# A change to a kernel

A Trainium2 kernel in raw Bass. Each change is traced through the code before it is run; then its result is given, and at the end why.

## The inputs

From the reference program:

~~~python
D_MODEL = 1024
BATCH = 1
SEQ = 1024
DEPTH = 2
DEC_BATCH = 8
DEC_SEQ = 1
PAST_LEN = 4096
PAGE_SIZE = 128
N_MIXERS = 2
N_CONV_LAYERS = (DEPTH + 1) // 2
N_ATTN_LAYERS = DEPTH // 2
CONV_WIDTH = 3
N_HEADS = 8
QK_NOPE_DIM = 128
QK_ROPE_DIM = 64
V_HEAD_DIM = 128
Q_LORA_RANK = 384
KV_LORA_RANK = 256
D_FF = 2816
ROPE_THETA = 10000.0
RMS_EPS = 1e-6
Q_BLOCK = 128
N_MOD = 6
ATTN_SCALE = (QK_NOPE_DIM + QK_ROPE_DIM) ** -0.5
kernel_name = 'hybrid_shortconv_mla_convffn_step'
~~~

The reference program's inputs, by name, type and shape:

~~~text
x_prompt: float32 [1, 1024, 1024]
x_sample: float32 [8, 1, 1024]
cache_kv_latent: float32 [1, 320, 128, 256]
cache_k_rope: float32 [1, 320, 128, 64]
state_mixconv: float32 [1, 8, 2, 1024]
state_ffnconv: float32 [2, 8, 2, 2816]
page_table: int32 [8, 32]
c_prompt: float32 [1, 1024]
c_sample: float32 [8, 1024]
mod_w: float32 [2, 1024, 6144]
mod_b: float32 [2, 6144]
norm_mix_pre: float32 [2, 1024]
norm_mix_post: float32 [2, 1024]
norm_ffn_pre: float32 [2, 1024]
norm_ffn_post: float32 [2, 1024]
sc_w_in: float32 [1, 1024, 3072]
sc_conv_w: float32 [1, 3, 1024]
sc_w_out: float32 [1, 1024, 1024]
mla_w_qa: float32 [1, 1024, 384]
mla_qa_norm: float32 [1, 384]
mla_w_qb: float32 [1, 384, 1536]
mla_w_kva: float32 [1, 1024, 320]
mla_kv_norm: float32 [1, 256]
mla_w_kvb: float32 [1, 256, 2048]
mla_w_o: float32 [1, 1024, 1024]
ffn_w_in: float32 [2, 1024, 5632]
ffn_conv_w: float32 [2, 3, 2816]
ffn_conv_b: float32 [2, 2816]
ffn_w_out: float32 [2, 2816, 1024]
~~~

## The kernel

This version passes the check below. Parts that the changes do not touch are left out, as marked.

~~~python
from contextlib import ExitStack, contextmanager
import numpy as np
import concourse.bass as bass
from concourse import mybir
F32 = mybir.dt.float32
F32R = mybir.dt.float32r
BF16 = mybir.dt.bfloat16
I32 = mybir.dt.int32
ALU = mybir.AluOpType
ACT = mybir.ActivationFunctionType
AX = mybir.AxisListType
P = 128
D = 1024
KD = D // P
TP = 1024
NS = 8
T = TP + NS
KT_TOK = TP // P
F = 2816
KF = F // P
UC, NU = T // 3, 3
PL = TP - (NU - 1) * UC
RB = UC // 4
H = 8
DN, DR, DV = 128, 64, 128
# ... lines 26 to 31 left out
SCALE = float(DN + DR) ** -0.5
NEG = -1e30
# ... lines 34 to 40 stand in the diff
class Block:
    def __init__(self, slot, done, before, kt, loads):
        self.slot, self.done, self.before, self.kt, self.loads = slot, done, before, kt, loads
def block_plan():
    last, loads = [0] * 9, [0] * 9
    blocks, first = [], {}
    def add(stage, slots, kts, dmas=None):
# ... lines 48 to 53 left out
    after = [4, 5] + [n % 5 for n in range(2 * KF - 2 + NU * KD * len(PARTS22))]
# ... lines 55 to 64 left out
class Tally:
# ... lines 66 to 72 left out
    def add(self, k=1):
        self.n += k
def wait(eng, sem, value):
    if isinstance(value, int) and value <= 0:
        return
    eng.wait_ge(sem, value)
# ... lines 79 to 89 left out
def build(nc, ins, outs):
# ... lines 91 to 99 left out
        at = room[0]
# ... lines 101 to 103 left out
    def at(name, shape, off, dt=F32):
        assert name not in names
        names.add(name)
        return nc.alloc_sbuf_tensor_at(name, shape, dt, offset=off, align_bytes=8)
    T4, U4 = T * 4, UC * 4
    WB = KD * P * 4
    A_H = arena(2 * KD * T4)
    A_U = arena(38528)
    A_W = arena(4 * 2 * WB)
    A_A = arena(2 * KF * U4)
    A_C = arena(11136)
    A_S = arena(2752)
    assert room[0] <= nc.sbuf_usable_end, (room[0], nc.sbuf_usable_end)
    A_M, A_MW, A_MA = A_U, A_U + KD * T4, A_U + KD * T4 + 9 * WB
    xT = at("xT", [P, KD, T], A_U)
    h_hi = at("h_hi", [P, KD, T], A_H, F32R)
    h_lo = at("h_lo", [P, KD, T], A_H + KD * T4, F32R)
# ... lines 121 to 124 left out
    w_lo = [at(f"w_lo{i}", [P, KD, P], o, F32R) for i, o in enumerate(slots_at)]
    w_hi = [at(f"w_hi{i}", [P, KD, P], o + WB, F32R) for i, o in enumerate(slots_at)]
# ... lines 127 to 132 left out
    xc = at("xc", [P, KD, UC], A_U)
    o_sb = at("o_sb", [P, KD, UC], A_U + KD * U4)
    off = A_U + 2 * KD * U4 + 2 * WB
# ... lines 136 to 141 left out
        off = c0[0]
# ... lines 143 to 145 left out
    modv = small("modv", [P, 2 * MODS * KD, MLANES])
# ... lines 147 to 154 left out
    ss_x = at("ss_x", [P, UC], A_S + U4)
# ... lines 156 to 160 left out
    csT = small("csT", [P, KD, MLANES])
    VA, VB = vec[:, 0, :], vec[:, 1, :]
    v_modb, v_scw, v_qan, v_kvn = VA[:, 0:96], VA[:, 96:120], VA[:, 120:123], VA[:, 123:125]
    v_norm = VB[:, 0:64]
# ... lines 165 to 176 stand in the diff
    mix_in = at("mix_in", [2 * NS, D], off); off += D * 4
    ffn_in = at("ffn_in", [2 * NS, 2, F], off); off += 2 * F * 4
    csil = at("csil", [MLANES, D], off); off += D * 4
    ptmp = at("ptmp", [P, KF, NS], off); off += 1024
    assert off <= A_A + 2 * KF * U4
    off = A_U
    a_sb = at("a_sb", [P, 2 + T], off); off += (2 + T) * 4 + 24
    y_sb = at("y_sb", [P, T], off); off += T4
    g_sb = [at(f"g_sb{i}", [P, T], off + i * T4) for i in range(2)]; off += 2 * T4
# ... lines 186 to 192 stand in the diff
    qn_hi = at("qn_hi", [P, KQ, T], A_M + KQ * T4, F32R)
    sqm = [at(f"sqm{i}", [P, T], A_M + (2 * KQ + i) * T4) for i in range(2)]
    kvbV = at("kvbV", [P, KC, H, DV], A_M + 2 * KQ * T4)
    kno = at("kno", [P, H, TP], A_M)
    v_sb = at("v_sb", [P, H, KT_TOK, DV], A_H)
# ... lines 198 to 200 left out
    off = slots_at[1]
# ... lines 202 to 208 left out
    off = A_MW
# ... lines 210 to 221 left out
    off = A_A + KQ * H * (DN + DR) * 4
    assert A_A - A_MA + KQ * H * (DN + DR) * 4 + 3 * T4 <= H * T4
    rsm = at("rsm", [P, T], off)
    off = A_MA
# ... lines 226 to 235 left out
    off = A_S
# ... lines 237 to 255 left out
    off = A_MW + KC * KTB + KTB // 2
# ... lines 257 to 260 left out
    off = kT_at[1] + KC * KTB + KTB // 2
# ... lines 262 to 268 left out
    off = (off + 31) // 32 * 32
# ... lines 270 to 272 left out
    with ExitStack() as ctx:
        ps = ctx.enter_context(nc.psum_tensor("ps", [P, 8, 512], F32))
        def bank(b):
            return ps[:, b, :]
        def upset(s):
            return ps[:, 3 * s:3 * s + NU, 0:UC]
        rs, stat_b = ps[:, 2, 0:UC], ps[0:RB, 2, UC:UC + 4]
        def chunked(ap):
            return ap.rearrange("p (c n) -> p c n", c=NU)
        def sem(name):
            return ctx.enter_context(nc.semaphore(name))
        const_ready = sem("const_ready")
        vec_in, c_loaded, mix_loaded, ffn_loaded = sem("vec_in"), sem("c_loaded"), sem("mix_loaded"), sem("ffn_loaded")
        x_loaded, xs_loaded, state_out = [sem("x_loaded0"), sem("x_loaded1")], sem("xs_loaded"), sem("state_out")
        csil_ready = sem("csil_ready")
# ... lines 288 to 294 stand in the diff
        a_e, mul_done, conv_done, act_done = sem("a_e"), sem("mul_done"), sem("conv_done"), sem("act_done")
# ... lines 296 to 300 left out
        so_added, sx_ready, sx_added = sem("so_added"), sem("sx_ready"), sem("sx_added")
        stat_ready, var_ready, root_ready = sem("stat_ready"), sem("var_ready"), sem("root_ready")
# ... lines 303 to 308 stand in the diff
        qc_mm, m1_e = sem("qc_mm"), sem("m1_e")
# ... lines 310 to 346 left out
        def up_cols(c):
            return slice(c * UC, (c + 1) * UC)
        def ring(j):
            return bank(3 + j % 5)
        def kt_part(m, j):
            if j < 8:
                return kT[m % 2][j // 4][:, (j % 4) * 512:(j % 4 + 1) * 512]
# ... lines 354 to 372 stand in the diff
        AL0 = {"so": 0, "d0": 2, "op": 8, "d1": 11}
# ... lines 374 to 427 left out
        def _(sp):
            def load(n, src):
                k = blocks[n]
                wait(sp, w_done, k.before)
                sp.dma_start(w_raw[k.slot][:, 0:k.kt, :], src).then_inc(raw_ready[k.slot], 16)
            def vrows(t, r0, src):
# ... lines 434 to 445 stand in the diff
            sp.dma_start(c_in[1:MLANES, :], c_sample).then_inc(c_loaded, 16)
            for z in range(2):
# ... lines 448 to 454 stand in the diff
            vrows(0, 120, qa_norm.rearrange("l (m p) -> (l m) p", p=P))
            vrows(0, 123, kv_norm.rearrange("l (m p) -> (l m) p", p=P))
            for n, v in enumerate((n_mix_pre, n_mix_post, n_ffn_pre, n_ffn_post)):
                vrows(1, 16 * n, v.rearrange("l (m p) -> (l m) p", p=P))
            vrows(1, 64, ffn_conv_b.rearrange("l (m p) -> (l m) p", p=P))
            for l in range(2):
# ... lines 461 to 469 stand in the diff
                if d % 2 == 0:
                    for m in range(KD):
                        load(n + m, src[:, :, m * P:(m + 1) * P])
# ... lines 473 to 484 left out
            for f in range(KD):
# ... lines 486 to 500 stand in the diff
            for m in range(KC):
                load(n1 + m, block_cols(w_kva, m * P))
            src = w_kva.rearrange("(k p) m -> p k m", p=P)
            k = blocks[n1 + 2]
            wait(sp, w_done, k.before)
            for half in range(2):
                sp.dma_start(w_raw[k.slot][:, :, half * DR:(half + 1) * DR], src[:, :, KR:KR + DR]
                             ).then_inc(raw_ready[k.slot], 16)
            load(n1 + 3, block_cols(w_qa, 0))
            sp.wait_ge(h_ready, 3 * NU)
            sp.dma_start(wq_raw[:].rearrange("p k h n -> p k (h n)"), w_qb.rearrange("(k p) m -> p k m", p=P)
                         ).then_inc(wq_in, 16)
            for g in range(2):
                sp.dma_start(tabC[g * DR:(g + 1) * DR, :], rope_tab[0:DR, :]).then_inc(tab_in, 16)
                sp.dma_start(tabS[g * DR:g * DR + DR // 2, :], rope_tab[DR + DR // 2:P, :]).then_inc(tab_in, 16)
                sp.dma_start(tabS[g * DR + DR // 2:(g + 1) * DR, :], rope_tab[DR:DR + DR // 2, :]).then_inc(tab_in, 16)
# ... lines 517 to 519 left out
            sp.wait_ge(qn_r, NU)
            for k in range(KC):
                sp.dma_start(kvbV[:, k], kvb_src[:, k, :, DN:DN + DV]).then_inc(kvv_in, 16)
            sp.wait_ge(nope_mm, NU * H)
            for k in range(KC):
                sp.dma_start(kvbK[:, k], kvb_src[:, k, :, 0:DN]).then_inc(kvk_in, 16)
# ... lines 526 to 542 left out
        def _(pool):
# ... lines 544 to 575 left out
            def load_act(d, i):
                c, k0, k1 = groups_of(d)[i]
# ... lines 578 to 583 left out
            def load_x(d, c):
                pool.dma_start(xc[:], x_d[c]).then_inc(xc_in, 16)
            def store_x(d, c):
                pool.wait_ge(x_new, 24 * d + KD * (c + 1))
                pool.dma_start(x_d[c], xc[:]).then_inc(x_out, 16)
            def down_moves(d):
                if d == 1 or d == 3:
                    k = down_block(d, 0, KD - 1, 0)
                    pool.wait_ge(w_done, k.done)
                    load_act(d, 2)
                    k = down_block(d, 0, KD - 1, 2)
                    pool.wait_ge(w_done, k.done)
# ... lines 596 to 600 left out
                pool.wait_ge(h_ready, NU * (d + 1) + 1)
                load_x(d, 1)
                if d == 1:
                    k = down_block(d, 1, KD - 1, 1)
                    pool.wait_ge(w_done, k.done)
                    load_act(d, 5)
                store_x(d, 1)
                pool.wait_ge(h_ready, NU * (d + 1) + 2)
                load_x(d, 2)
# ... lines 610 to 615 stand in the diff
            load_act(0, 0)
            load_act(0, 1)
            store_tail(D, mix_p, mix_s[:, 1, :], 2)
# ... lines 619 to 672 left out
            for c in range(NU):
                for t0, n in y_tiles(c):
                    pool.wait_ge(yt_ea, yt + 1)
                    pool.wait_ge(yt_ed, yt + 1)
                    dst = y_sample if t0 == PL and c == NU - 1 else y_prompt[c * UC + t0:c * UC + t0 + n, :]
# ... lines 678 to 681 left out
                    if yt == 3:
                        k = down_block(3, 1, KD - 1, 1)
                        pool.wait_ge(w_done, k.done)
# ... lines 685 to 692 left out
        def _(act):
            split = [0]
            def hi_to(n):
                while split[0] <= min(n, len(blocks) - 1):
                    k = blocks[split[0]]
                    act.wait_ge(raw_ready[k.slot], k.loads)
                    act.activation(w_hi[k.slot][:, 0:k.kt, :], w_raw[k.slot][:, 0:k.kt, :], ACT.Copy
                                   ).then_inc(hi_ready, 1)
                    split[0] += 1
# ... lines 702 to 704 left out
            for t in range(KT_TOK + 1):
                w = P if t < KT_TOK else NS
                act.wait_ge(xt_t, 2 * t + 1)
                act.activation(xT[:, 0:4, t * P:t * P + w], bank(3 + 2 * t % 3).rearrange("p (k t) -> p k t", k=4)[:, :, 0:w],
# ... lines 709 to 715 stand in the diff
            def square_x(j, m, src, tiles):
                wait(act, x_new, KD * j + m + 1 - KD * NU if j >= NU else 0)
                wait(act, sx_added, 7 * j + max(1, m - 2) if m >= 2 else 7 * j - 1 + m)
                act.activation(tiles[m % 2][:], src[:, m, :], ACT.Square).then_inc(sx_ready, 1)
            def h_round(j, m, u, b):
                c = j % NU
                act.wait_ge(u_ready, KD * j + m + 1)
# ... lines 723 to 727 left out
            def mod(l, kind):
                return modv[:, (l * MODS + kind) * KD:(l * MODS + kind + 1) * KD, :]
            act.preload_act_table(ACT.Sqrt)
            act.wait_ge(xt_ea, KT_TOK + 1)
            act.wait_ge(xt_ed, KT_TOK + 1)
            for c in range(NU):
                for m in range(KD):
# ... lines 735 to 742 stand in the diff
            def out_tile(d, c, m):
# ... lines 744 to 754 left out
                wait(act, so_added, k + max(1, m - 2) if m >= 2 else k - 1 + m)
# ... lines 756 to 758 left out
            def act_hi_group(d, i):
                c, k0, k1 = groups_of(d)[i]
# ... lines 761 to 763 left out
                act.activation(hi, raw, ACT.Copy).then_inc(ah_ready, 1)
            def q_post(d, c):
                return NU + 6 * d + (2 * c if d < 3 else c) + 1
            def down8(d):
                b = first[DOWN[d]]
                l = d // 2
                j0 = NU * (d + 1)
                B = mod(l, 3)
# ... lines 772 to 816 left out
            def down22(d):
                b = first[DOWN[d]]
                l = d // 2
                j0 = NU * (d + 1)
                more = d < 3
                B = mod(1, 0)
# ... lines 823 to 868 left out
            def gate_hi(stage, f, dst):
                act.wait_ge(g_ready, UP0[stage] + f + 1)
                act.activation(dst[:, f, :], g_sb[f % 2][:, 0:UC], ACT.Copy).then_inc(gh_ready, 1)
            def conv_in(stage, f, n, parity):
                k = blocks[n]
                act.wait_ge(w_done, k.done)
                wait(act, conv_done, UP0[stage] + f)
                act.activation(chunked(a_sb[:, 2:2 + T]), upset(parity), ACT.Copy).then_inc(a_e, 1)
            hi_to(2)
            for f in range(KD):
                b = first["sc"] + 3 * f
                hi_to(b + 4)
                if f == 0:
# ... lines 882 to 895 stand in the diff
                act.preload_act_table(ACT.Silu)
                stage, n0 = f"f{l}", first[f"f{l}"]
                for f in range(KF):
                    b = n0 + 2 * f
                    hi_to(b + 3)
# ... lines 901 to 914 left out
            def m1_done(n):
                act.wait_ge(w_done, blocks[n1 + n].done)
# ... lines 917 to 969 left out
            def vk_out(j, dst):
                act.wait_ge(vk_mm, j + 1)
                src = ring(j) if len(dst.shape) == 2 else ring(j).rearrange("p (h n) -> p h n", n=DV)
# ... lines 973 to 998 left out
            def turned_out(n):
# ... lines 1000 to 1002 left out
                for item in range(i // 4 + 1):
                    k0, k1 = 4 * item, min(4 * item + 4, i + 1)
# ... lines 1005 to 1059 left out
        def _(dve):
            steps = Tally()
            split = [0]
            def step(ins):
                ins.then_inc(dve_step, 1)
                steps.add()
            def settle():
                dve.wait_ge(dve_step, steps())
            def lo_to(n):
                while split[0] <= min(n, len(blocks) - 1):
                    k = blocks[split[0]]
                    dve.wait_ge(hi_ready, k.done)
                    dve.tensor_tensor(w_lo[k.slot][:, 0:k.kt, :], w_raw[k.slot][:, 0:k.kt, :],
                                      w_hi[k.slot][:, 0:k.kt, :].bitcast(F32), ALU.subtract
                                      ).then_inc(w_ready, 1)
                    split[0] += 1
# ... lines 1076 to 1081 left out
            dve.tensor_copy(csT[:], bank(1)[:, 0:KD * MLANES].rearrange("p (k c) -> p k c", k=KD)).then_inc(setup_e, 1)
# ... lines 1083 to 1095 left out
            def vectors_in():
# ... lines 1097 to 1102 left out
                for l, src in enumerate((bank(2)[:, P:P + 2 * NS * KF], bank(1)[:, P:P + 2 * NS * KF])):
                    taps(src, KF, vec[:, 2 + l, :], prev_ffn[:, l])
                dve.sem_inc(setup_e, 1)
            def mod(l, kind):
# ... lines 1107 to 1125 stand in the diff
                step(dve.reciprocal(dst, w))
                settle()
                step(dve.tensor_tensor(w, dst, v, ALU.mult))
# ... lines 1129 to 1131 left out
                dve.scalar_tensor_tensor(dst, w, 1.5, dst, ALU.add, ALU.mult).then_inc(sem_, by)
            def inv_root(q):
                dve.wait_ge(stat_ready, q)
                dve.tensor_scalar(t_var[:, 0:4], stat_b, 1.0 / D, EPS, ALU.mult, ALU.add).then_inc(var_ready, 1)
                dve.wait_ge(root_ready, q)
                newton(4, inv_ready)
            def rs_in(q):
                dve.wait_ge(rs_ready, q)
# ... lines 1140 to 1148 stand in the diff
                    add_squares(7 * (NU * d + c), m, ss_o, sq, so_added)
            def modulate_s(j, x, u, A, B, rs):
                step(dve.tensor_tensor(tmp_s[:], x[:, :, -NS:], A[:, :, 1:MLANES], ALU.mult))
                settle()
                step(dve.tensor_tensor(tmp_s[:], tmp_s[:], rs[:, PL:UC].unsqueeze(1).to_broadcast([P, KD, NS]), ALU.mult))
                settle()
                step(dve.tensor_tensor(u[:, :, PL:UC], tmp_s[:], B[:, :, 1:MLANES], ALU.add))
                settle()
            def modulate(j, x, u, A, B, rs=rs):
                c = j % NU
                n = UC
                if c == NU - 1:
                    n = PL
                    modulate_s(j, x, u, A, B, rs)
# ... lines 1163 to 1169 stand in the diff
                    dve.wait_ge(hh_ready, KD * j + m + 1)
                    if c == NU - 1 and m == 0:
                        dve.tensor_tensor(h_lo[:, :, TP:T], u[:, :, PL:UC], h_hi[:, :, TP:T].bitcast(F32), ALU.subtract)
                    cols = slice(c * UC, c * UC + n)
                    ins = dve.scalar_tensor_tensor(h_lo[:, m, cols], u[:, m, 0:n], B[:, m, 0:1],
# ... lines 1175 to 1180 stand in the diff
                    settle()
                    step(dve.tensor_tensor(tmp_s[:], tmp_s[:], rs[:, PL:UC].unsqueeze(1).to_broadcast([P, KD, NS]),
                                           ALU.mult))
# ... lines 1184 to 1186 left out
            def scale_tiles(d, c, G, ms):
                n = UC if c < NU - 1 else PL
                t = 24 * d + KD * c
                for m in ms:
                    dve.scalar_tensor_tensor(o_sb[:, m, 0:n], o_sb[:, m, 0:n], G[:, m, 0:1], rs[:, 0:n],
                                             ALU.mult, ALU.mult).then_inc(t_done, 1)
                dve.wait_ge(xc_in, 16 * (NU * d + c + 1))
                for m in ms:
# ... lines 1195 to 1217 stand in the diff
                dve.wait_ge(ah_ready, AL0[DOWN[d]] + i + 1)
                dve.tensor_tensor(lo, raw, hi.bitcast(F32), ALU.subtract).then_inc(al_ready, 1)
# ... lines 1220 to 1223 left out
            def down8(d, kt, t0):
                b, l, j0 = first[DOWN[d]], d // 2, NU * (d + 1)
                G, A, B = mod(l, 2), mod(l, 4), mod(l, 3)
# ... lines 1227 to 1267 left out
                for m in range(1, KD):
                    add_x(j0 + 2, m, sqx)
                lo_to(b + KD + 3)
# ... lines 1271 to 1278 stand in the diff
                    dve.wait_ge(y_out[yt % 4], 16 * (yt // 4))
                dve.tensor_copy(y_tok[yt % 4][0:n, 4:KD, :], bank((1, 4)[yt % 2])[0:n, :].rearrange("p (k n) -> p k n", k=4)
                                ).then_inc(yt_ed, 1)
            def down22(d, t0):
                b, j0 = first[DOWN[d]], NU * (d + 1)
                l = d // 2
                more = d < 3
                G, A, B = mod(l, 5), mod(1, 1), mod(1, 0)
# ... lines 1287 to 1328 left out
                if more:
                    for m in range(1, KD):
                        add_x(j0 + 2, m, sqx)
                    lo_to(i0 + 5)
# ... lines 1333 to 1340 stand in the diff
                        yt += 1
# ... lines 1342 to 1360 left out
            def gate(stage, f, n, parity):
                k = blocks[n]
                dve.wait_ge(w_done, k.done)
                wait(dve, g_out[f % 2], 8 * UP0[stage] + 16 * (f // 2))
                dve.tensor_tensor(chunked(g_sb[f % 2][:]), chunked(y_sb[:]), upset(parity), ALU.mult).then_inc(g_ready, 1)
# ... lines 1366 to 1369 left out
            def conv_start(h):
                dve.wait_ge(h_ready, h)
# ... lines 1372 to 1376 left out
            for f in range(KD):
                b = first["sc"] + 3 * f
                if f:
                    gate("sc", f - 1, b - 1, 1 - f % 2)
# ... lines 1381 to 1392 stand in the diff
                dve.tensor_tensor(chunked(a_sb[:, 2:2 + T]), chunked(a_sb[:, 2:2 + T]), upset(1 - f % 2), ALU.mult
                                  ).then_inc(mul_done, 1)
                lo_to(b + 5)
# ... lines 1396 to 1407 stand in the diff
            dve.sem_inc(tail_ready, 1)
# ... lines 1409 to 1614 left out
        def _(pe):
            def trans(out, in_):
                r = in_.shape[0]
                return pe.transpose(out, in_, ident[0:r, 0:r])
            def mod_product(j):
                src, b, n = mod_tile(j)
# ... lines 1621 to 1637 stand in the diff
                    mod_product(j)
                if p in MOD_TURN:
# ... lines 1640 to 1646 stand in the diff
                    pe.wait_ge(u_ready, KD)
                spread(bank((2, 5, 2)[c])[:, 0:UC], 4 * c).then_inc(rs_ready, 1)
            def token_sums(out, src):
                for t in range(src.shape[1] // RB):
                    ins = pe.matmul(out[:, t:t + 1], src[:, t * RB:(t + 1) * RB], ones[:, 0:1], start=True, stop=True,
                                    skip_group_check=True)
                return ins
            def spread(out, k0):
                for t in range(4):
                    ins = pe.matmul(out[:, t * RB:(t + 1) * RB], t_inv[:, k0 + t:k0 + t + 1].to_broadcast([RB, P]),
                                    ident[0:RB, 0:RB], start=True, stop=True, skip_group_check=True)
                return ins
# ... lines 1659 to 1663 left out
            for n in range(2 * (KT_TOK + 1)):
# ... lines 1665 to 1671 left out
                for k in range(4):
                    c = (4 * half + k) * P
                    src = x_in[:, t, c:c + P] if t < KT_TOK else xs_in[:, c:c + P]
                    w = P if t < KT_TOK else NS
# ... lines 1676 to 1694 stand in the diff
                ins = trans(bank(2)[:, k * 2 * NS:(k + 1) * 2 * NS], mix_in[:, k * P:(k + 1) * P])
            ins.then_inc(setup_t, 1)
            pe.wait_ge(ffn_loaded, 16)
            for l in range(2):
# ... lines 1699 to 1709 stand in the diff
                wait(pe, var_ready, q - 1)
                token_sums(stat_b, ss_x).then_inc(stat_ready, 1)
            def stat_o(q, d, c):
                pe.wait_ge(so_added, 7 * (NU * d + c + 1))
                wait(pe, var_ready, q - 1)
                token_sums(stat_b, ss_o).then_inc(stat_ready, 1)
# ... lines 1716 to 1722 stand in the diff
                    pe.wait_ge(u_ready, KD * (NU * (d + 1) + c))
                else:
                    pe.wait_ge(t_done, 24 * d + KD * c)
                spread(rs, 0).then_inc(rs_ready, 1)
# ... lines 1727 to 1737 left out
            def up_part(n, s, cs, between=None):
                k = blocks[n]
                pe.wait_ge(w_ready, k.done)
                for c in cs:
# ... lines 1742 to 1747 stand in the diff
                if prev is not None:
                    pe.wait_ge(o_e, 24 * d + prev + 1)
                o = bank(o_tile(d, c, m))[:, 0:UC]
                for n, (k0, k1) in enumerate(parts):
                    k = down_block(d, c, m, n)
                    if d % 2 or c == 0:
                        pe.wait_ge(w_ready, k.done)
# ... lines 1755 to 1767 left out
                    if d % 2 or c == NU - 1:
                        ins.then_inc(w_done, 1)
# ... lines 1770 to 1816 left out
            def ahead(d, a, v):
                h = NU * (d + 1)
                pe.wait_ge(h_ready, h + 2)
                wait(pe, o_e, 24 * d + 16 + 4)
                q = q_post(d, 2)
                up_part(a, 0, [0], {3: lambda: stat_o(q, d, 2), 7: lambda: spread_o(q, d, 2)})
                up_part(a, 0, [1])
# ... lines 1824 to 1838 stand in the diff
            for f in range(1, KD):
                p, n = f % 2, b + 3 * f
                pe.wait_ge(mul_done, f)
                up_part(n, p, range(NU))
# ... lines 1843 to 1987 left out
            def scores(n):
# ... lines 1989 to 1996 left out
                for b in range(i // 4 + 1):
                    k0, k1 = 512 * b, min(512 * b + 512, (i + 1) * P)
                    o = out[:, k0:k1]
                    pe.matmul(o, qno[:, h, rows], kno[:, h, k0:k1], start=True, stop=False)
                    if b == i // 4:
                        pe.matmul(out[:, k1 - P:k1], ident_b[:], mask_b[:], start=False, stop=False,
                                  skip_group_check=True)
# ... lines 2004 to 2051 left out
            def decode_scores(m):
# ... lines 2053 to 2058 left out
                for k in range(KC):
                    for g in range(4):
                        pe.matmul(rows(g), qlat[:, k, b, :], kT[z][k][:, g * 512:(g + 1) * 512], start=k == 0, stop=False,
                                  skip_group_check=True)
# ... lines 2063 to 2110 left out
            for k in range(KC):
                o = bank(3)[:, k * NS * H:(k + 1) * NS * H]
                pe.matmul(o, lat_row[:, k * P:(k + 1) * P], e_diag[:].rearrange("p b h -> p (b h)"), start=True, stop=False,
                          skip_group_check=True)
# ... lines 2115 to 2144 left out
def kernel(**inputs):
# ... lines 2146 to 2148 left out
    arrays, ins, outs = {}, [], []
    for name in _INS:
# ... lines 2151 to 2156 left out
        ins.append(nc.dram_tensor(f"in_{name}", a.shape, mybir.dt.from_np(a.dtype), kind="ExternalInput").ap())
    arrays["in_rope"] = rope_table()
    ins.append(nc.dram_tensor("in_rope", (P, T), F32, kind="ExternalInput").ap())
    for name, shape in _OUTS:
        outs.append(nc.dram_tensor(f"out_{name}", shape, F32, kind="ExternalOutput").ap())
# ... lines 2162 to 2164 left out
~~~

## The check

Each version is built for the chip and then run in the instruction-level simulator with its race detector on. The run must end, and the outputs must be finite and agree with the reference within bounds. A version can fail by a data race, a semaphore race, a deadlock, NaN or inf, wrong values, a read of memory that it has not written, or a refusal by the build. The simulator fills memory that was never written with NaN and refuses most reads of bytes that still belong to an earlier tile. The race detector takes semaphore waits and drains, with what follows from them, as order. Queue order serves between TensorE's matmuls and transposes, except in the row-tile case below; on another engine it does not order a compute instruction's write after an earlier compute instruction's read, whatever the distance. It also counts as data races, when nothing orders them, two engines on one PSUM bank and 32-partition quadrant, reads included; two matmuls from different row tiles of one tiling mode into one bank and quadrant; and two Pool instructions in which different Q7 cores both read or both write the same 16 partitions, the cores being counted from each operand's start partition. A wait on an engine's compute instruction covers its earlier compute instructions. Most reads of SBUF or PSUM bytes last written under another tensor's name are refused, padding included.

## Change 1, to the kernel above

~~~diff
--- before.py
+++ after.py
@@ -34,7 +34,7 @@
 TAIL = 2 + NS
 MODS = 6
 MLANES = 1 + NS
-MH = 3 * D
+MH = 2 * D
 MG = MH // 8
 PARTS8 = [(0, 8)]
 PARTS22 = [(0, 8), (8, 16), (16, 22)]
@@ -165,12 +165,13 @@
     v_cb = VB[:, 64:108]
     x_in = at("x_in", [P, KT_TOK, D], A_H)
     mod_raw = [at(f"mod_raw{b}", [P, MH], o + i * MH * 4)
-               for b, (o, i) in enumerate(((A_W, 0), (A_W, 1), (A_H + KT_TOK * D * 4, 0), (A_H + KT_TOK * D * 4, 1)))]
-    mod_late = [at(f"mod_late{b}", [P, MH], A_A + 2 * KD * U4 + b * MH * 4) for b in range(3)]
+               for b, (o, i) in enumerate((o, i) for o in (A_W, A_H + KT_TOK * D * 4) for i in range(4))]
+    mod_late = [at(f"mod_late{b}", [P, MH], A_A + 2 * KD * U4 + b * MH * 4) for b in range(4)]
     u8 = at("u8", [P, KD, UC], A_A)
     sqs = [at(f"sqs{i}", [P, UC], A_A + KD * U4 + i * U4) for i in range(2)]
-    off = A_A + KD * U4 + 2 * U4
-    mrow = [at("mrow0", [P, 2, MG], off)]; off += 2 * MG * 4
+    ss3 = [at(f"ss3_{i}", [P, UC], A_A + KD * U4 + (2 + i) * U4) for i in range(2)] + [ss_x]
+    off = A_A + KD * U4 + 4 * U4
+    mrow = [at("mrow0", [P, 2 * MG], off)]; off += 2 * MG * 4
     xs_in = at("xs_in", [NS, D], off); off += D * 4
     c_in = at("c_in", [MLANES, D], off); off += D * 4
     packs = at("packs", [P, 4, P], off); off += 4 * P * 4
@@ -186,7 +187,7 @@
     tail = at("tail", [P, KF, TAIL], off); off += KF * TAIL * 4 + 16
     tail_t = at("tail_t", [TAIL, F], A_U)
     off = (off + 31) // 32 * 32
-    mrow.append(at("mrow1", [P, 2, MG], off)); off += 2 * MG * 4
+    mrow.append(at("mrow1", [P, 2 * MG], off)); off += 2 * MG * 4
     assert off <= slots_at[4] and F * 4 <= 3 * T4
     q_raw = at("q_raw", [P, KQ, T], A_M)
     qn_lo = at("qn_lo", [P, KQ, T], A_M, F32R)
@@ -288,7 +289,7 @@
         setup_t, setup_e = sem("setup_t"), sem("setup_e")
         xt_t, xt_ea, xt_ed = sem("xt_t"), sem("xt_ea"), sem("xt_ed")
         mod_loaded = [sem(f"mod_loaded{b}") for b in range(4)]
-        mod_mm, mod_ea, mod_ed = sem("mod_mm"), sem("mod_ea"), sem("mod_ed")
+        mod_mm, mod_ea = sem("mod_mm"), sem("mod_ea")
         mod_t, mod_done = sem("mod_t"), sem("mod_done")
         raw_ready = [sem(f"raw_ready{i}") for i in range(9)]
         hi_ready, w_ready, w_done = sem("hi_ready"), sem("w_ready"), sem("w_done")
@@ -303,6 +304,7 @@
         inv_ready, rs_ready, invm_ready, rsm_ready = sem("inv_ready"), sem("rs_ready"), sem("invm_ready"), sem("rsm_ready")
         xc_in, t_done, x_new, x_out = sem("xc_in"), sem("t_done"), sem("x_new"), sem("x_out")
         u_ready, hh_ready, h_ready = sem("u_ready"), sem("hh_ready"), sem("h_ready")
+        hk_ready = sem("hk_ready")
         dve_step = sem("dve_step")
         x_saved = sem("x_saved")
         tab_in, wq_in, kvv_in, kvk_in = sem("tab_in"), sem("wq_in"), sem("kvv_in"), sem("kvk_in")
@@ -354,19 +356,19 @@
             return kTr[m % 2][:, (j - 8) * 512:(j - 7) * 512]
         def mod_tile(j):
             if j < KD:
-                return mod_raw[j % 4], j % 4, 16 * (j // 4 + 1)
-            b = (j - KD) % 3
-            return mod_late[b], b, 32 + 16 * ((j - KD) // 3 + 1)
+                return mod_raw[j], j // 2, 32
+            b = (j - KD) % 4
+            return mod_late[b], b, 32 + 16 * ((j - KD) // 4 + 1)
         def mod_src(j):
             h, k = j // KD, j % KD
-            return mod_w[h // 2][k * P:(k + 1) * P, h % 2 * MH:(h % 2 + 1) * MH]
-        MOD_STEPS = {p: (KD + 2 * i, KD + 2 * i + 1) for i, p in enumerate((1, 2, 3, 4, 6, 7, 8, 9, 11, 12, 13, 14))}
+            return mod_w[h // 3][k * P:(k + 1) * P, h % 3 * MH:(h % 3 + 1) * MH]
+        MOD_STEPS = {p: range(KD + 3 * i, min(KD + 3 * i + 3, 6 * KD)) for i, p in enumerate(range(2, 16))}
         MOD_PART = {j: p for p, js in MOD_STEPS.items() for j in js}
-        MOD_TURN = {5: 1, 10: 2, 15: 3}
+        MOD_TURN = {MOD_PART[KD * h + KD - 1] + 1: h for h in range(1, 6)}
         def modg(h, b):
-            return modv[:, h * 24 + 12 * b:h * 24 + 12 * (b + 1), :].rearrange("p (g i) c -> p i g c", g=4)
+            return modv[:, h * 16 + 8 * b:h * 16 + 8 * (b + 1), :].rearrange("p (g i) c -> p i g c", g=4)
         def modb(h, b):
-            return v_modb[:, h * 24 + 12 * b:h * 24 + 12 * (b + 1)].rearrange("p (g i) -> p i g", g=4)
+            return v_modb[:, h * 16 + 8 * b:h * 16 + 8 * (b + 1)].rearrange("p (g i) -> p i g", g=4)
         blocks, first = block_plan()
         UP0 = {"sc": 0, "f0": KD, "f1": KD + KF}
         DOWN = ["so", "d0", "op", "d1"]
@@ -434,12 +436,10 @@
                 sp.dma_start(packs[r0:r0 + src.shape[0], t, :], src).then_inc(vec_in, 16)
             def load_mod(j):
                 dst, b, _ = mod_tile(j)
-                if KD <= j < KD + 3:
+                if KD <= j < KD + 4:
                     sp.wait_ge(setup_e, 3)
                     sp.wait_ge(mod_mm, KD)
-                if j >= KD + 3:
-                    sp.wait_ge(mod_mm, j - 2)
-                elif 4 <= j < KD:
+                if j >= KD + 4:
                     sp.wait_ge(mod_mm, j - 3)
                 sp.dma_start(dst[:], mod_src(j)).then_inc(mod_loaded[b], 16)
             sp.dma_start(c_in[0:1, :], c_prompt).then_inc(c_loaded, 16)
@@ -448,7 +448,7 @@
                 sp.dma_start(x_in[:, 4 * z:4 * z + 4, :], x_prompt[512 * z:512 * z + 512, :].rearrange("(t p) d -> p t d", p=P)
                              ).then_inc(x_loaded[z], 16)
             sp.dma_start(xs_in[:], x_sample).then_inc(xs_loaded, 16)
-            for j in range(4):
+            for j in range(KD):
                 load_mod(j)
             vrows(0, 0, mod_b.rearrange("l (m p) -> (l m) p", p=P))
             vrows(0, 96, sc_conv_w.rearrange("k (m p) -> (k m) p", p=P))
@@ -461,9 +461,7 @@
                 vrows(2 + l, 0, ffn_conv_w[l].rearrange("k (m p) -> (k m) p", p=P))
             sp.dma_start(mix_in[:], state_mix.rearrange("b k d -> (b k) d")).then_inc(mix_loaded, 16)
             sp.dma_start(ffn_in[:], state_ffn.rearrange("l b k d -> (b k) l d")).then_inc(ffn_loaded, 16)
-            for j in range(4, KD):
-                load_mod(j)
-            sp.wait_ge(mod_mm, 6)
+            sp.wait_ge(mod_mm, 4)
             def load_down(d, w):
                 src = w.rearrange("(k p) m -> p k m", p=P)
                 n = first[DOWN[d]]
@@ -486,15 +484,15 @@
                 for u, c in enumerate((D, 2 * D, 0)):
                     n = 3 * f + u
                     if n == 4:
-                        for j in range(KD, KD + 3):
+                        for j in range(KD, KD + 4):
                             load_mod(j)
                         sp.wait_ge(h_ready, NU)
                         sp.wait_ge(x_saved, 16 * NU)
                     load(n, block_cols(sc_w_in, c + f * P))
-                    for j in range(KD + 3, 4 * KD):
-                        if MOD_PART[j - 3] + 5 == n:
+                    for j in range(KD + 4, 6 * KD):
+                        if MOD_PART[j - 4] + 5 == n:
                             load_mod(j)
-            sp.wait_ge(mod_mm, 4 * KD)
+            sp.wait_ge(mod_mm, 6 * KD)
             load_down(0, sc_w_out)
             load_ffn(0)
             n1 = first["m1"]
@@ -610,6 +608,7 @@
                 store_x(d, 2)
             pool.wait_ge(xt_ea, KT_TOK + 1)
             pool.wait_ge(xt_ed, KT_TOK + 1)
+            pool.wait_ge(mod_mm, KD - 1)
             for c in range(NU):
                 pool.dma_start(x_d[c], xT[:, :, up_cols(c)]).then_inc(x_saved, 16)
             store_g("sc", KD)
@@ -709,7 +708,7 @@
                                ACT.Copy).then_inc(xt_ea, 1)
             def mod_evac(h):
                 act.wait_ge(mod_mm, KD * (h + 1))
-                act.activation(mrow[h > 0][:, 0, :], bank(6)[:, 0:MG], ACT.Copy).then_inc(mod_ea, 1)
+                act.activation(mrow[h > 0][:], bank(6 + h % 2), ACT.Copy).then_inc(mod_ea, 1)
             def root(q):
                 act.wait_ge(var_ready, q)
                 act.activation(t_root[:, 0:4], t_var[:, 0:4], ACT.Sqrt).then_inc(root_ready, 1)
@@ -735,8 +734,8 @@
                     square_x(c, m, xT[:, :, up_cols(c)], sqs)
             act.wait_ge(var_ready, NU)
             act.activation(t_root, t_var, ACT.Sqrt).then_inc(root_ready, NU)
+            hi_to(1)
             mod_evac(0)
-            hi_to(1)
             for c in range(NU):
                 for m in range(KD):
                     h_round(c, m, u8, mod(0, 0))
@@ -882,14 +881,11 @@
                     act.wait_ge(x_saved, 16 * NU)
                 else:
                     gate_hi("sc", f - 1, act8_hi)
-                if f == 5:
-                    mod_evac(3)
                 conv_in("sc", f, b, f % 2)
-                if f == 3:
-                    mod_evac(2)
                 hi_to(b + 5)
-                if f == 1:
-                    mod_evac(1)
+                for h in range(1, 6):
+                    if MOD_PART[KD * h + KD - 1] // 3 == f:
+                        mod_evac(h)
             gate_hi("sc", KD - 1, act8_hi)
             down8(0)
             def up(l):
@@ -1107,19 +1103,18 @@
                 return modv[:, (l * MODS + kind) * KD:(l * MODS + kind + 1) * KD, :]
             def gain(n, l):
                 return v_norm[:, (2 * n + l) * KD:(2 * n + l + 1) * KD].unsqueeze(2).to_broadcast([P, KD, MLANES])
-            def mod_evac(h):
-                dve.wait_ge(mod_mm, KD * (h + 1))
-                dve.tensor_copy(mrow[h > 0][:, 1, :], bank(7)[:, 0:MG]).then_inc(mod_ed, 1)
             def mod_finish(h):
-                l, s = h // 2, h % 2
                 dve.wait_ge(mod_t, h + 1)
                 for b in range(2):
-                    dve.tensor_tensor(modg(h, b), bank(6 + b)[:, 0:MG].rearrange("p (i g w) -> p i g w", g=4, w=32)[:, :, :, 0:MLANES],
-                                      modb(h, b).unsqueeze(3).to_broadcast([P, 3, 4, MLANES]), ALU.add).then_inc(mod_done, 1)
+                    dve.tensor_tensor(modg(h, b), bank(6 + h % 2).rearrange("p (b i g w) -> p b i g w", b=2, g=4, w=32)[:, b, :, :, 0:MLANES],
+                                      modb(h, b).unsqueeze(3).to_broadcast([P, 2, 4, MLANES]), ALU.add).then_inc(mod_done, 1)
                 dve.wait_ge(mod_done, 2 * (h + 1))
-                step(dve.scalar_tensor_tensor(mod(l, 3 * s + 1), mod(l, 3 * s + 1), 1.0, gain(2 * s, l),
-                                              ALU.add, ALU.mult))
-                step(dve.tensor_tensor(mod(l, 3 * s + 2), mod(l, 3 * s + 2), gain(2 * s + 1, l), ALU.mult))
+                for n in (2 * h, 2 * h + 1):
+                    l, kind = n // MODS, n % MODS
+                    if kind % 3 == 1:
+                        step(dve.scalar_tensor_tensor(mod(l, kind), mod(l, kind), 1.0, gain(kind // 3 * 2, l), ALU.add, ALU.mult))
+                    if kind % 3 == 2:
+                        step(dve.tensor_tensor(mod(l, kind), mod(l, kind), gain(kind // 3 * 2 + 1, l), ALU.mult))
                 settle()
             def newton(k, sem_, by=1):
                 dst, v, w = t_inv[:, 0:k], t_var[:, 0:k], t_root[:, 0:k]
@@ -1140,9 +1135,9 @@
             def add_squares(n, m, dst, tiles, sem_):
                 wait(dve, sem_, n + m - 1)
                 dve.tensor_tensor(dst[:], (tiles[0] if m == 1 else dst)[:], tiles[m % 2][:], ALU.add).then_inc(sem_, 1)
-            def add_x(j, m, tiles):
+            def add_x(j, m, tiles, dst=ss_x):
                 dve.wait_ge(sx_ready, KD * j + m + 1)
-                add_squares(7 * j, m, ss_x, tiles, sx_added)
+                add_squares(7 * j, m, dst, tiles, sx_added)
             def add_o(d, c, m):
                 if m:
                     dve.wait_ge(o_e, 24 * d + KD * c + m + 1)
@@ -1163,7 +1158,7 @@
                 for m in range(KD):
                     dve.scalar_tensor_tensor(u[:, m, 0:n], x[:, m, 0:n], A[:, m, 0:1], rs[:, 0:n], ALU.mult, ALU.mult
                                              ).then_inc(u_ready, 1)
-            def h_low(j, u, B, ms):
+            def h_low(j, u, B, ms, tile_sem=None):
                 c = j % NU
                 n = UC if c < NU - 1 else PL
                 for m in ms:
@@ -1175,6 +1170,18 @@
                                                    h_hi[:, m, cols].bitcast(F32), ALU.add, ALU.subtract)
                     if m == KD - 1:
                         ins.then_inc(h_ready, 1)
+                    elif tile_sem is not None:
+                        ins.then_inc(tile_sem, 1)
+            def last_h(d, A, B):
+                j = NU * (d + 2) - 1
+                rs = bank(7)[:, 0:UC]
+                modulate_s(j, xc, xc, A, B, rs)
+                for m in range(KD + 1):
+                    if m < KD:
+                        dve.scalar_tensor_tensor(xc[:, m, 0:PL], xc[:, m, 0:PL], A[:, m, 0:1], rs[:, 0:PL], ALU.mult, ALU.mult
+                                                 ).then_inc(u_ready, 1)
+                    if m:
+                        h_low(j, xc, B, [m - 1], hk_ready)
             def scale_o(d, c, G):
                 if c == NU - 1:
                     step(dve.tensor_tensor(tmp_s[:], o_sb[:, :, PL:UC], G[:, :, 1:MLANES], ALU.mult))
@@ -1195,23 +1202,28 @@
                     dve.wait_ge(t_done, t + m + 1)
                     dve.tensor_tensor(xc[:, m, 0:n], xc[:, m, 0:n], o_sb[:, m, 0:n], ALU.add).then_inc(x_new, 1)
             for c in range(NU):
-                wait(dve, stat_ready, c)
                 for m in range(1, KD):
-                    add_x(c, m, sqs)
+                    add_x(c, m, sqs, ss3[c])
             dve.wait_ge(stat_ready, NU)
             dve.tensor_scalar(t_var, ps[0:RB, 2, UC:UC + 4 * NU], 1.0 / D, EPS, ALU.mult, ALU.add).then_inc(var_ready, NU)
             dve.wait_ge(root_ready, NU)
             newton(4 * NU, inv_ready, NU)
             vectors_in()
-            mod_evac(0)
+            lo_to(1)
             mod_finish(0)
             for c in range(NU):
                 rs_in(c + 1)
                 wait(dve, h_ready, c)
-                modulate(c, xT[:, :, up_cols(c)], u8, mod(0, 1), mod(0, 0), bank((2, 5, 2)[c])[:, 0:UC])
-                if c == 0:
-                    lo_to(1)
-                h_low(c, u8, mod(0, 0), range(KD))
+                A, B, x, rs_c, n = mod(0, 1), mod(0, 0), xT[:, :, up_cols(c)], bank((2, 5, 2)[c])[:, 0:UC], UC
+                if c == NU - 1:
+                    n = PL
+                    modulate_s(c, x, u8, A, B, rs_c)
+                for m in range(KD + 1):
+                    if m < KD:
+                        dve.scalar_tensor_tensor(u8[:, m, 0:n], x[:, m, 0:n], A[:, m, 0:1], rs_c[:, 0:n], ALU.mult, ALU.mult
+                                                 ).then_inc(u_ready, 1)
+                    if m:
+                        h_low(c, u8, B, [m - 1], hk_ready)
             def act_lo_group(d, i):
                 c, k0, k1 = groups_of(d)[i]
                 hi, lo, raw = act_at(d, c, k0, k1)
@@ -1271,8 +1283,7 @@
                 inv_root(q_post(d, 2) + 1)
                 rs_in(q_post(d, 2) + 1)
                 x_stored(d, 2)
-                modulate(j0 + 2, xc, xc, A, B)
-                h_low(j0 + 2, xc, B, range(KD))
+                last_h(d, A, B)
             def y_out_tile(yt, n):
                 dve.wait_ge(yt_mm, 2 * yt + 2)
                 if yt >= 4:
@@ -1333,8 +1344,7 @@
                     inv_root(q_post(d, 2) + 1)
                     rs_in(q_post(d, 2) + 1)
                     x_stored(d, 2)
-                    modulate(j0 + 2, xc, xc, A, B)
-                    h_low(j0 + 2, xc, B, range(KD))
+                    last_h(d, A, B)
                 else:
                     for _, n in y_tiles(2):
                         y_out_tile(yt, n)
@@ -1381,12 +1391,6 @@
                 lo_to(b + 4)
                 if f:
                     gate_low("sc", f - 1, act8_hi, act8_lo)
-                if f == 2:
-                    mod_finish(1)
-                if f == 3:
-                    mod_evac(2)
-                if f == 5:
-                    mod_evac(3)
                 dve.wait_ge(a_e, f + 1)
                 k = blocks[b + 1]
                 dve.wait_ge(w_done, k.done)
@@ -1396,12 +1400,9 @@
                 dve.wait_ge(mul_done, f + 1)
                 conv("sc", f, v_scw, KD, prev_mix)
                 dve.wait_ge(conv_done, f + 1)
-                if f == 1:
-                    mod_evac(1)
-                if f == 3:
-                    mod_finish(2)
-                if f == 5:
-                    mod_finish(3)
+                for h in range(1, 6):
+                    if (MOD_PART[KD * h + KD - 1] + 1) // 3 == f:
+                        mod_finish(h)
             gate("sc", KD - 1, first["so"] - 1, (KD - 1) % 2)
             dve.wait_ge(g_ready, KD)
             settle()
@@ -1621,17 +1622,16 @@
                 h, k = j // KD, j % KD
                 pe.wait_ge(mod_loaded[b], n)
                 if k == 0:
-                    wait(pe, mod_done, 2 * h)
+                    wait(pe, mod_done, 2 * (h - 1))
                 for g in range(8):
-                    ins = pe.matmul(bank(6 + g // 4)[32 * (g % 4):32 * (g % 4) + MLANES, 0:MG], csT[:, k, :],
-                                    src[:, g * MG:(g + 1) * MG], start=k == 0, stop=k == KD - 1, skip_group_check=True)
+                    o = bank(6 + h % 2)[32 * (g % 4):32 * (g % 4) + MLANES, g // 4 * MG:(g // 4 + 1) * MG]
+                    ins = pe.matmul(o, csT[:, k, :], src[:, g * MG:(g + 1) * MG], start=k == 0, stop=k == KD - 1,
+                                    skip_group_check=True)
                 ins.then_inc(mod_mm, 1)
             def mod_turn(h):
                 pe.wait_ge(mod_ea, h + 1)
-                pe.wait_ge(mod_ed, h + 1)
-                for b in range(2):
-                    for i in range(3):
-                        ins = trans(bank(6 + b)[:, i * P:(i + 1) * P], mrow[h > 0][:, b, i * P:(i + 1) * P])
+                for i in range(4):
+                    ins = trans(bank(6 + h % 2)[:, i * P:(i + 1) * P], mrow[h > 0][:, i * P:(i + 1) * P])
                 ins.then_inc(mod_t, 1)
             def mods_after(p):
                 for j in MOD_STEPS.get(p, ()):
@@ -1640,7 +1640,7 @@
                     mod_turn(MOD_TURN[p])
             def first_stat(c):
                 pe.wait_ge(sx_added, 7 * (c + 1))
-                token_sums(ps[0:RB, 2, UC + 4 * c:UC + 4 * c + 4], ss_x).then_inc(stat_ready, 1)
+                token_sums(ps[0:RB, 2, UC + 4 * c:UC + 4 * c + 4], ss3[c]).then_inc(stat_ready, 1)
             def first_spread(c):
                 pe.wait_ge(inv_ready, NU)
                 if c == 2:
@@ -1676,19 +1676,18 @@
                     ins = trans(bank(3 + n % 3)[:, k * P:k * P + w], src)
                 ins.then_inc(xt_t, 1)
             pe.wait_ge(setup_e, 2)
-            mod_product(0)
+            for j in range(4):
+                mod_product(j)
             first_stat(0)
-            mod_product(1)
-            mod_product(2)
+            mod_product(4)
             first_stat(1)
-            mod_product(3)
+            mod_product(5)
             first_stat(2)
+            mod_product(6)
             pe.wait_ge(vec_in, 16 * 11)
             for t, r in enumerate((125, 108, 66, 66)):
                 ins = trans(bank(0)[:, t * P:t * P + r], packs[0:r, t, :])
             ins.then_inc(setup_t, 1)
-            mod_product(4)
-            mod_product(5)
             pe.wait_ge(var_ready, NU)
             pe.wait_ge(mix_loaded, 16)
             for k in range(KD):
@@ -1699,11 +1698,10 @@
                 for k in range(KF):
                     ins = trans(bank(2 - l)[:, P + k * 2 * NS:P + (k + 1) * 2 * NS], ffn_in[:, l, k * P:(k + 1) * P])
                 ins.then_inc(setup_t, 1)
-            mod_product(6)
             mod_product(7)
+            pe.wait_ge(setup_e, 3)
             mod_turn(0)
-            pe.wait_ge(setup_e, 3)
-            for c in range(NU):
+            for c in range(2):
                 first_spread(c)
             def stat_x(q, j):
                 pe.wait_ge(sx_added, 7 * (j + 1))
@@ -1716,7 +1714,7 @@
             def spread_x(q, d, c):
                 pe.wait_ge(inv_ready, q)
                 pe.wait_ge(t_done, 24 * d + KD * (c + 1))
-                spread(rs, 0).then_inc(rs_ready, 1)
+                spread(rs if c < NU - 1 else bank(7)[:, 0:UC], 0).then_inc(rs_ready, 1)
             def spread_o(q, d, c):
                 pe.wait_ge(inv_ready, q)
                 if d < 3 or c == 0:
@@ -1742,6 +1740,19 @@
                     ins = product(n, upset(s)[:, c, :], c, between)
                     if c == NU - 1:
                         ins.then_inc(w_done, 1)
+            def pair_tiles(a, v, c, k0, h0):
+                for t in range(KD):
+                    if t < KD - 1:
+                        pe.wait_ge(hk_ready, k0 + t + 1)
+                    else:
+                        pe.wait_ge(h_ready, h0 + 1)
+                    for n, s in ((a, 0), (v, 1)):
+                        k, o = blocks[n], upset(s)[:, c, :]
+                        pe.matmul(o, w_hi[k.slot][:, t, :], h_hi[:, t, up_cols(c)], start=t == 0, stop=False)
+                        pe.matmul(o, w_hi[k.slot][:, t, :], h_lo[:, t, up_cols(c)], start=False, stop=False)
+                        ins = pe.matmul(o, w_lo[k.slot][:, t, :], h_hi[:, t, up_cols(c)], start=False, stop=t == KD - 1)
+                        if t == KD - 1 and c == NU - 1:
+                            ins.then_inc(w_done, 1)
             def out_tile(d, c, m, between):
                 parts = parts_of(d)
                 prev = o_before(d, c, m)
@@ -1824,15 +1835,14 @@
                 up_part(v, 1, [0])
                 up_part(v, 1, [1], {3: lambda: stat_x(q + 1, h + 2)})
                 spread_x(q + 1, d, 2)
-                pe.wait_ge(h_ready, h + 3)
-                up_part(a, 0, [2])
-                up_part(v, 1, [2])
+                pair_tiles(a, v, NU - 1, (KD - 1) * (NU + d), h + 2)
             b = first["sc"]
+            for n in (b, b + 1):
+                pe.wait_ge(w_ready, blocks[n].done)
             for c in range(NU):
-                pe.wait_ge(h_ready, c + 1)
-                up_part(b, 0, [c])
-                up_part(b + 1, 1, [c])
-            mods_after(1)
+                pair_tiles(b, b + 1, c, (KD - 1) * c, c)
+                if c == 0:
+                    first_spread(2)
             pe.wait_ge(a_e, 1)
             up_part(b + 2, 0, range(NU))
             mods_after(2)
~~~

### Trace

1. The diff in order.
 - MH 3072 → 2048 and MG 384 → 256, so six mod groups h=0..5 and 48 row tiles.
 - `mod_raw` becomes 8 tiles, `mod_late` 4. New `ss3`; `mrow` is flat.
 - `mod_ed` goes, `hk_ready` arrives.
 - `mod_tile`, `MOD_STEPS`, `MOD_TURN`, `modg` and `modb` are re-indexed.
 - SP: load order and waits change. Pool: one added wait.
 - ACT: `mod_evac` takes all of bank 6+h%2; `hi_to(1)` is earlier.
 - DVE: `mod_evac` is removed, `mod_finish` re-indexed, `last_h` reads bank 7, and the first h loop interleaves modulation with `h_low`.
 - PE: mod products in one bank, a moved `first_spread(2)`, and `pair_tiles` replacing `up_part` for the first pair and for `ahead`.

2. SBUF space. U4=1376. From A_A: 11008+4·1376=16512; mrow0 +2048=18560; xs_in 22656; c_in 26752; packs 28800; mix_in 32896; ffn_in 55424; csil 59520; ptmp 60544. The limit 2·22·1376 is 60544, so `assert off <= A_A + 2 * KF * U4` holds with nothing left. `mod_late` ends at 22016+32768=54784. `mod_raw` fills A_W's 32768 bytes and ends at A_H+65536 of 66048. mrow1: 4160+4128+8256+896=17440, plus 2048, below `slots_at[4]` if that is A_U+22016 as the o_sb layout suggests; the old, larger tile passed the same assert. Space is sound.

3. Do weights land on unread `mod_raw` tiles in A_W? SP's `sp.wait_ge(mod_mm, 4)` covers tiles 0..3, the A_W ones. The earlier `hi_to(1)` writes `w_hi` only after `raw_ready`, hence after that wait. Tiles 4..7 lie under h_hi/h_lo. ACT reaches `h_round` after `mod_evac(0)` has waited mod_mm 8, and DVE reaches `h_low` after mod_t 1. Ordered.

4. `mod_late` overlaps xs_in, c_in, packs, mix_in and ffn_in. Its first loads wait `setup_e` 3 and `mod_mm` 8; `dve.sem_inc(setup_e, 1)` stands at the end of `vectors_in`, past the setup transposes. Reloads wait `mod_mm >= j-3`: tile 12 reuses tile 8's buffer and needs value 9, exactly tile 8's product. Closed.

5. `ss3_0` and `ss3_1` at 13760..16512 are first written by `add_squares` at m=1 (from `tiles[0]` and `tiles[1]`), then read by `first_stat(c)` after 7(c+1) increments. The removed `stat_ready` wait guarded reuse of a single buffer; three buffers make it unnecessary.

6. Can the schedule deadlock? MOD_PART of tile 15 is 4, 23→7, 31→9, 39→12, 47→15, so turns fall at 5, 8, 10, 13, 16. ACT evacuates at f=1,2,3,4,5 and DVE finishes at f=1,2,3,4,5. Load 8 waits on tile 14's load, which needs mod_mm 11, reached at part 2. At the start, PE's `mod_turn(0)` needs ACT's evac, which needs loads 0 and 1, which need only mod_mm 4. No cycle appears in the printed lines. Whether `mods_after(16)` is called is in a left-out line.

7. Reuse of banks 6/7: group h waits `mod_done` 2(h-1), which group h-2 reaches when finished. h=2 waits for 2, after both adds of h=0. The bank order closes.

8. What do the accumulation bits do inside one mod bank? g=0 writes quadrant 0, columns 0..255; g=4 writes quadrant 0, columns 256..511, of the same bank. Both use `start=k == 0`. The Trainium skill's PSUM page says a first matmul clears the written-bits of the whole 2 KiB bank on the quadrants it touches. So at k=0, g=4 clears g=0's bits; at k=1, g=0 overwrites instead of adding. The k=0 term is lost for g=0..3 in every group. The old code gave g//4 its own bank. Modulations come out finite and wrong: a certain value fault, seen only at the final comparison.

9. First h loop, banks. `upset(0)[:, c]` is bank c, `upset(1)[:, c]` is bank 3+c. Scale rows sit in `bank((2, 5, 2)[c])[:, 0:UC]`. For c=0 the scale is in bank 2 and `pair_tiles` writes 0 and 3. `first_spread(2)` overwrites bank 2 only after `pe.wait_ge(u_ready, KD)`, all eight reads of c=0. For c=1 the scale is in bank 5 and the pair writes 1 and 4. Both are disjoint.

10. For c=2 the scale is in bank 2, and the pair writes `upset(0)[:, 2, :]`, the same `ps[:, 2, 0:UC]`, plus bank 5. When may the first product start? `k0 = (KD-1)*2 = 14`, so t=0 waits `hk_ready` 15. DVE order is scale m=0, scale m=1, `h_low` tile 0 (hk_ready 15), scale m=2, and so on. After 15, DVE still has `scalar_tensor_tensor(u8[:, m...], ..., rs_c[:, 0:n], ...)` for m=2..7, all reading bank 2.

11. Does another wait hold PE back? The waits before it are `w_ready` of blocks b and b+1, and hk_ready/h_ready values of c=0 and c=1. None counts c=2's `u_ready`. The `h_ready` wait comes only at t=7. The old code waited `h_ready` c+1 before writing bank 2, and that wait is what vanished. So PE writes the bytes DVE is reading, in the same bank and all four quadrants, with no order: a data race and a bank collision.

12. Same pattern in `ahead`: `spread_x` for c=2 goes to bank 7 and `last_h` reads bank 7, while `pair_tiles` writes banks 2 and 5. That pair does not repeat the clash.

13. Weighing. Two faults are firm: lost k=0 terms in the mod sums, and PE writing bank 2 while DVE reads the scale for m=2..7. The race is unordered whatever the timing, and the detector meets it in the first projection, while wrong sums show only when outputs are compared. The forecast is a data race.

Verdict before the run: it fails with a data race (chance of passing: 3 in 100).

### Result

The version failed with a data race.

~~~text
PsumBankConflict: PSUM bank conflict (core 0): PE WRITE(ps) and the earlier DVE READ(ps) both use PSUM bank 2, partitions 0-31, and nothing orders them: the earlier instruction is DVE instruction #96 and engine PE is only synchronized with DVE instructions through #95.
Prior Instruction I-4524 : DVE TensorScalarPtr out=[dt.float32@u8_120_set+688:[[2752, 128], [1, 336]]] in=[dt.float32@xT_49_set+2752:[[8256, 128], [1, 336]], dt.float32@modv_91_set+90:[[864, 128], [1, 1]], dt.float32@ps_set+1024:[[4096, 128], [1, 336]]] op0=AluOpType.mult reverse0=False op1=AluOpType.mult reverse1=False apply_transpose=False is_tensor_scalar_addr=False is_scalar_tensor_tensor=True is_tensor_tensor_scan=False negate_second_output=False  update:S[u_ready]++1
Current Instruction I-8461 :  PE Matmult wait:S[hk_ready]>=15 out=[dt.float32@ps_set+1024:[[4096, 128], [1, 344]]] in=[dt.float32r@h_hi_50_set+688:[[8256, 128], [1, 344]], dt.float32r@w_hi0_71_set:[[1024, 128], [1, 128]]] start_tensor_calc=True stop_tensor_calc=False tile_size=(128, 128) tile_position=(0, 0) 
~~~

## Trying a fix

Steps 10 and 11 found it: PE, past `hk_ready` 15, writes bank 2 unordered against DVE instruction #96, a read of c=2's scale row. Bank 7 idles until part 2, so moving the row keeps the interleaving. Step 8's cleared written-bits are mended too.

~~~diff
--- before.py
+++ after.py
@@ -1215,5 +1215,5 @@
                 rs_in(c + 1)
                 wait(dve, h_ready, c)
-                A, B, x, rs_c, n = mod(0, 1), mod(0, 0), xT[:, :, up_cols(c)], bank((2, 5, 2)[c])[:, 0:UC], UC
+                A, B, x, rs_c, n = mod(0, 1), mod(0, 0), xT[:, :, up_cols(c)], bank((2, 5, 7)[c])[:, 0:UC], UC
                 if c == NU - 1:
                     n = PL
@@ -1626,5 +1626,5 @@
                 for g in range(8):
                     o = bank(6 + h % 2)[32 * (g % 4):32 * (g % 4) + MLANES, g // 4 * MG:(g // 4 + 1) * MG]
-                    ins = pe.matmul(o, csT[:, k, :], src[:, g * MG:(g + 1) * MG], start=k == 0, stop=k == KD - 1,
+                    ins = pe.matmul(o, csT[:, k, :], src[:, g * MG:(g + 1) * MG], start=k == 0 and g < 4, stop=k == KD - 1,
                                     skip_group_check=True)
                 ins.then_inc(mod_mm, 1)
@@ -1646,5 +1646,5 @@
                 if c == 2:
                     pe.wait_ge(u_ready, KD)
-                spread(bank((2, 5, 2)[c])[:, 0:UC], 4 * c).then_inc(rs_ready, 1)
+                spread(bank((2, 5, 7)[c])[:, 0:UC], 4 * c).then_inc(rs_ready, 1)
             def token_sums(out, src):
                 for t in range(src.shape[1] // RB):
~~~

The c=2 pair writes banks 2 and 5, whose reads precede `hk_ready` 15; bank 7 is free, and mod group 1 enters it after `h_ready` 3. For g >= 4 the bits were just cleared by g - 4, so k=0 overwrites and later terms add. No count or space changes. The risk is left-out code: bank 7's other users, `mods_after(16)`, and faults the early stop hid. Chance of passing: 80 in 100.

The patched version passed the check.

The pass bears out both mends together; neither was run alone, and the patched version was not run on a chip. The patch cures the race and gives up nothing of the change. The `u_ready` 8 wait and late place of `first_spread(2)` are now unneeded, but the pair's `h_ready` 1 wait already implies that order. That bank 7 "idles until part 2" rested partly on left-out lines; the pass agrees. Speed was not timed.

## Why change 1 failed

Two engines on one PSUM bank and quadrant need order; the rule comes from the message and the Trainium skill's PSUM page. Before the change, `pe.wait_ge(h_ready, c + 1)` held PE until every scale read of c was done.

The second fault has its own rule, from the same page: of two sums open in one bank and quadrant, only the first matmul issued there may start with a clear. The later sum, on other columns, finds its bits clear and overwrites.

On a chip, the race would do harm if the accesses overlap: the page gives `PSUM_COLLISION` with wrong reads, and the matmul also overwrites the scale.

The trace in hindsight. The forecast was right, and steps 10 and 11 decided it. Step 11's list of waits is incomplete: `first_spread(2)` also waits for `inv_ready` 3 and `u_ready` 8 before that matmul, but neither covers c=2's reads, so its conclusion stands. Step 8's second fault did run in the failing version, since group 0's products precede the first pair, but the run stopped before the outputs were compared. The patched version does not have it. Step 2 guessed `slots_at[4]`; the build reached simulation, so that assert held. Step 6 left the call of `mods_after(16)` to unseen code. The failing run stopped before it could settle that; the patched version ran to its end, and `mod_finish(5)` waits for `mod_t` 6, so the last turn was made.

To carry over. When a wait for a whole block is split into per-tile waits, list every buffer the old wait also protected, including a PSUM bank still read for later tiles that the first early matmul overwrites.
